# A change to a kernel

A Trainium2 kernel in raw Bass. Each change is traced through the code before it is run; then its result is given, and at the end why.

## The inputs

From the reference program:

~~~python
D_MODEL = 1024
BATCH = 1
SEQ = 1024
DEPTH = 1
DEC_BATCH = 8
DEC_SEQ = 1
PAST_LEN = 8192
PAGE_SIZE = 128
MIX_WIDTH = D_MODEL
SSM_WIDTH = MIX_WIDTH // 2
CONV_WIDTH = MIX_WIDTH - SSM_WIDTH
SSM_GROUP = 16
N_SSM_GROUPS = SSM_WIDTH // SSM_GROUP
SSM_STATE = 64
CONV_K = 3
CONV_HEADS = 8
D_FF = 2816
IN_PROJ_WIDTH = SSM_WIDTH + 3 * CONV_WIDTH
EPS = 1e-6
DT_MIN = 1e-3
DT_MAX = 1e-1
kernel_name = "hymba_s5_shortconv_macaron_step"
~~~

The reference program's inputs, by name, type and shape:

~~~text
x_prompt: float32 [1, 1024, 1024]
x_sample: float32 [8, 1, 1024]
state_ssm_re: float32 [1, 8, 32, 64]
state_ssm_im: float32 [1, 8, 32, 64]
state_conv: float32 [1, 8, 2, 512]
ffn1_norm: float32 [1, 1024]
ffn1_w_gate: float32 [1, 1024, 2816]
ffn1_w_up: float32 [1, 1024, 2816]
ffn1_w_down: float32 [1, 2816, 1024]
mix_norm: float32 [1, 1024]
w_in: float32 [1, 1024, 2048]
ssm_lambda_re: float32 [1, 32, 64]
ssm_lambda_im: float32 [1, 32, 64]
ssm_log_dt: float32 [1, 32]
ssm_b_re: float32 [1, 32, 64, 16]
ssm_b_im: float32 [1, 32, 64, 16]
ssm_c_re: float32 [1, 32, 16, 64]
ssm_c_im: float32 [1, 32, 16, 64]
ssm_d: float32 [1, 512]
ssm_w_glu: float32 [1, 512, 512]
ssm_b_glu: float32 [1, 512]
conv_w: float32 [1, 3, 512]
w_out: float32 [1, 1024, 1024]
ffn2_norm: float32 [1, 1024]
ffn2_w_gate: float32 [1, 1024, 2816]
ffn2_w_up: float32 [1, 1024, 2816]
ffn2_w_down: float32 [1, 2816, 1024]
final_norm: float32 [1024]
~~~

## The kernel

This version passes the check below. Parts that the changes do not touch are left out, as marked.

~~~python
from contextlib import ExitStack
import numpy as np
import concourse.bass as bass
from concourse import mybir
F32 = mybir.dt.float32
F32R = mybir.dt.float32r
ALU = mybir.AluOpType
ACT = mybir.ActivationFunctionType
P = 128
D = 1024
DC = D // P
SEQ = 1024
DEC = 8
S8 = 8
NK = SEQ // S8
NT = SEQ + DEC
TB = 3
TW = NT // TB
QW = TW // 4
XN = TB * DC
FF = 2816
NF = FF // P
W = 512
WC = W // P
G = 32
GP = G // 2
C16 = 16
# ... lines 28 to 37 left out
class Unit:
    def __init__(self, slot, before):
        self.slot, self.before = slot, before
    def full(self, bank):
        return 3 * self.before + bank + 1
    def at(self, step):
        return Unit(self.slot, self.before + step)
def plan():
    units, used, weights, loaded = {}, [0, 0], {}, [0, 0, 0]
    def weigh(name, slot, times=1):
        weights[name] = (slot, loaded[slot])
        loaded[slot] += times
    def add(name, slot, weighted=False, times=1, weights_in=None):
# ... lines 51 to 58 left out
    for j, slot in enumerate((2, 1, 0, 1)):
# ... lines 60 to 85 left out
    weigh("up2_rest", 1, NF - 1)
    used[1] += NF - 1
    weigh("last2", 0)
    return units, weights
UNITS, WEIGHTS = plan()
FIRST_UP = {"1": WEIGHTS["up1"], "2": WEIGHTS["up2_first"]}
UP = {"1": WEIGHTS["up1"][1], "2": WEIGHTS["up2_rest"][1] - 1}
GATE = {"1": WEIGHTS["gate1"][1], "2": WEIGHTS["gate2"][1]}
WEIGHTED = [("u", j) for j in range(WC)]
for _c in range(WC):
    WEIGHTED += [("xc", _c), ("gc", _c), ("gb", _c)]
WEIGHTED += [("glu", j) for j in range(WC)]
DOWN1, DOWNC, DOWNS, DOWN2 = 0, NF, NF + WC, NF + 2 * WC
ND = 2 * NF + 2 * WC
TILES = TB * DC
def down_weights(d):
    special = {NF - 1: "last1", DOWNS + WC - 1: "last_s", ND - 1: "last2"}
    return WEIGHTS[special[d]] if isinstance(d, int) and d in special else (2, d)
# ... lines 104 to 106 left out
def hybrid_trunk(nc, a, o):
    ctx = ExitStack()
    def sb(name, shape, dt=F32, stack=ctx):
        return stack.enter_context(nc.sbuf_tensor(name, shape, dt))
    def sem(name):
        return ctx.enter_context(nc.semaphore(name))
    def dram(name, shape):
        return nc.dram_tensor(name, shape, F32, kind="Internal").ap()
    with ctx:
        HT = sb("HT", [P, DC, NT])
        RAW = sb("RAW", [P, 3, D])
# ... lines 118 to 120 left out
        ONES = sb("ONES", [P, P])
        S = sb("S", [P, NT])
        T = sb("T", [P, NT])
        GAIN = sb("GAIN", [P, 3, DC])
        EPSC = sb("EPSC", [P, 1])
# ... lines 126 to 131 left out
        RQ = sb("RQ", [QW, 2 * TB, 4])
# ... lines 133 to 137 left out
        st = ExitStack()
        XD = sb("XD", [DEC, D], F32, st)
        JUNK = sb("JUNK", [P, D], F32, st)
        st.close()
        WT = sb("WT", [P, GP, 2, P], F32, st)
        st.close()
        HH = sb("HH", [P, 2, NT], F32R)
        HL = sb("HL", [P, 2, NT], F32R)
        st = ExitStack()
        PROD = sb("PROD", [P, 2, GP, C16], F32, st)
        st.close()
        CARR = sb("CARR", [P, 2, P], F32, st)
# ... lines 150 to 156 stand in the diff
        st.close()
        CS = sb("CS", [P, 2, P], F32, st)
        st.close()
        ST1 = sb("ST1", [P, 2, GP, GP], F32, st)
# ... lines 161 to 166 stand in the diff
        Z = sb("Z", [P, 2, 8, YC], F32, st)
        st.close()
        ZH = sb("ZH", [P, WC, NT], F32R, st)
        ZL = sb("ZL", [P, WC, NT], F32R, st)
        st.close()
        XH = sb("XH", [P, DC, NT], F32R)
        XL = sb("XL", [P, DC, NT], F32R)
        st = ExitStack()
# ... lines 175 to 178 left out
        st2 = ExitStack()
# ... lines 180 to 200 left out
        AB = [[ctx.enter_context(nc.psum_tensor(f"bank{s}{b}", [P, 512], F32)) for b in range(3)] for s in range(2)]
        DB = [ctx.enter_context(nc.psum_tensor(f"bank_down{b}", [P, 512], F32)) for b in range(2)]
        UD = dram("u_scratch", [W, NT])
# ... lines 204 to 206 left out
        banks_full = [sem("banks_full_0"), sem("banks_full_1")]
        banks_free = [sem("banks_free_0"), sem("banks_free_1")]
# ... lines 209 to 212 left out
        h_ready = sem("h_ready")
        down_full = sem("down_full")
        down_free = sem("down_free")
        gate_done = sem("gate_done")
        x_in = [sem(f"x_in_{s}") for s in range(S8 + 1)]
# ... lines 218 to 222 left out
        xt_full = sem("xt_full")
        xt_free = sem("xt_free")
# ... lines 225 to 232 stand in the diff
        rt_done = sem("rt_done")
        rcp_done = sem("rcp_done")
# ... lines 235 to 237 left out
        spread_free = sem("spread_free")
        gain_in = sem("gain_in")
        gains_in = sem("gains_in")
# ... lines 241 to 247 left out
        c_done = sem("c_done")
        disc_a = sem("disc_a")
        disc_p = sem("disc_p")
        den_inv = sem("den_inv")
        pool_step = sem("pool_step")
# ... lines 253 to 256 left out
        u_out = [sem(f"u_out_{j}") for j in range(WC)]
# ... lines 258 to 263 left out
        conv_step = sem("conv_step")
# ... lines 265 to 275 left out
        out_full = sem("out_full")
        out_free = sem("out_free")
# ... lines 278 to 285 stand in the diff
            DOWNC + WC - 1: ((AB[0][1], UNITS[("gc", 3)]), (AB[0][2], UNITS[("gc", 3)])),
            DOWNS + WC - 1: ((AB[0][1], UNITS[("glu", 2)]), (AB[0][2], UNITS[("glu", 2)])),
            ND - 1: ((AB[0][2], UNITS["gate2"].at(NF - 1)), (AB[1][2], UNITS["up2"].at(NF - 1))),
# ... lines 289 to 292 left out
        def down_bank(d, t):
# ... lines 294 to 299 left out
            return (DB[n], TILES * d + t - 1) if n < 2 else alone[d][n - 2]
        def x_bank(s):
# ... lines 302 to 318 stand in the diff
            eng.wait_ge(banks_free[unit.slot], 3 * unit.before + bank)
        def last_tile(d):
            return TILES * (d + 1)
# ... lines 322 to 327 left out
        def weights_of(name):
# ... lines 329 to 331 left out
            first = {"u": 0, "xc": W, "gb": 2 * W, "gc": 3 * W}[what] // P
# ... lines 333 to 336 left out
        def _(sp):
            def load(slot, n, src):
                if not (isinstance(n, int) and n == 0):
                    sp.wait_ge(w_split[slot], n)
                dst = RAW[:, slot, :]
                if len(src.shape) == 3:
                    dst = dst.rearrange("p (c m) -> p c m", m=P)[:, 0:src.shape[1]]
# ... lines 344 to 365 left out
            ffn_rest("1", a["ffn1_w_gate"][0], a["ffn1_w_up"][0], a["ffn1_w_down"][0], DOWN1)
            for j in range(3):
# ... lines 368 to 374 stand in the diff
            def store_u(j):
                unit = UNITS[("u", j)]
                sp.wait_ge(banks_free[unit.slot], unit.full(2))
                sp.dma_start(UD[j * P:(j + 1) * P, :], (S, T)[j % 2][:, :]).then_inc(u_out[j], 16)
# ... lines 379 to 388 left out
            ug = UD.rearrange("(g c) n -> c g n", c=C16)
# ... lines 390 to 462 left out
        def _(pe):
# ... lines 464 to 467 left out
            def bank_wait(unit, b):
                if isinstance(unit.before, int) and unit.before == 0:
                    return
                pe.wait_ge(banks_free[unit.slot], 3 * unit.before + b - 2)
            def down_tile(d, par, tb, j):
                slot = down_weights(d)[0]
# ... lines 474 to 479 stand in the diff
                    pe.wait_ge(down_free, free)
                out = out[:, 0:TW]
# ... lines 482 to 487 left out
            def down_block(d, par, tb):
                pe.wait_ge(h_ready, 3 * d + tb + 1)
# ... lines 490 to 511 left out
            def project_two(units, weights, k, after):
                for tb in range(TB):
                    for unit in units:
                        bank_wait(unit, tb)
                    for group in (((0, 1),) if k > 0 and tb < TB - 1 else ((0,), (1,))):
# ... lines 517 to 520 left out
                        for c in range(DC):
                            m = slice(c * P, (c + 1) * P)
                            if group[0] == 0:
                                pe.wait_ge(*low_count(k, DC * tb + c))
                            for n in group:
                                slot = weights[n][0]
                                last = product3(AB[units[n].slot][tb][:, 0:TW], WH[:, slot, m], WL[:, slot, m],
                                                XH[:, c, cols(tb)], XL[:, c, cols(tb)], c == 0, c == DC - 1)
                                if c == DC - 1:
# ... lines 530 to 562 stand in the diff
                if between is not None:
                    between()
                def step(f, par):
                    project(ug.at(f), (0, f + GATE[which]))
                    project(uu.at(f), (1, f + UP[which]), down=(f + (down - 1), par))
                step(1, 0)
                step(2, 1)
                with pe.Fori(1, (NF - 2) // 2) as i:
                    step(i * 2 + 1, 0)
                    step(i * 2 + 2, 1)
                step(NF - 1, 0)
# ... lines 574 to 586 left out
            def x_spread(s):
                m = P if s < S8 else DEC
                bank, earlier = x_bank(s)
                if earlier is not None:
                    pe.wait_ge(spread_free, earlier + 1)
                pe.wait_ge(diag_x, s + 1)
                pe.matmul(bank[:, 0:m], ONES[0:m, :], R[0:m, s * P:s * P + m], start=True, stop=True
                          ).then_inc(spread_full, 1)
            def x_next(transposes, spreads):
                for s in transposes:
# ... lines 597 to 602 stand in the diff
                pe.transpose(DB[0][:, 0:96], PAR[:, :], IDENT[0:96, 0:96]).then_inc(par_full, 1)
                pe.wait_ge(c_in, 64)
                for ri in range(2):
                    if ri == 1:
                        pe.wait_ge(par_free, 1)
# ... lines 608 to 620 stand in the diff
            pe.wait_ge(disc_p, 4)
            for n in range(8):
# ... lines 623 to 627 left out
                last.then_inc(banks_full[unit.slot], 1)
# ... lines 629 to 695 left out
            last.then_inc(banks_full[unit.slot], 3)
# ... lines 697 to 699 left out
            for j in range(WC):
                if j >= 2:
                    pe.wait_ge(down_free, TILES * (DOWNS + j - 2) + 20)
                project(UNITS[("glu", j)], WEIGHTS[("glu", j)], ZH, ZL, WC, x_wait=zw if j == 0 else None)
                if j >= 1:
# ... lines 705 to 711 stand in the diff
            def out_tile(s):
                if s >= 3:
                    pe.wait_ge(out_free, s - 2)
                last_col = (s + 1) * NK if s < S8 else NT
                pe.wait_ge(down_free, TILES * d + DC * -(-last_col // TW))
# ... lines 717 to 730 left out
        def _(act):
            def split_hi(slot, n, k=DC, unit=None, down=None):
                act.wait_ge(raw_full[slot], (n + 1) * 16)
                if unit is not None:
                    act.wait_ge(banks_full[unit.slot], unit.full(2))
                if down is not None:
                    act.wait_ge(down_full, last_tile(down))
                act.activation(WH[:, slot, 0:k * P], RAW[:, slot, 0:k * P], ACT.Copy).then_inc(w_hi[slot], 1)
            def h_hi(d, par, tb, wait):
                act.wait_ge(*wait)
                if not (isinstance(d, int) and d < 2):
                    act.wait_ge(down_full, TILES * (d - 1))
# ... lines 743 to 803 stand in the diff
                def step(f, par):
                    split_hi(1, f + wu, unit=uu.at(f - 1))
# ... lines 806 to 836 left out
            def x_rms(s):
                src, m = (X[:, s, :], P) if s < S8 else (XD[:, :], DEC)
                act.wait_ge(x_in[s], 16)
                if s > 0:
                    act.wait_ge(sq_x, s)
                act.activation(JUNK[0:m, :], src, ACT.Square, accum_out=SS[0:m, s, 0:1]).then_inc(sq_x, 1)
                act.wait_ge(sq_x, s + 1)
                act.activation(RS[0:m, s:s + 1], SS[0:m, s, 0:1], ACT.Sqrt, bias=EPSC[0:m, :], scale=1.0 / D
                               ).then_inc(sqrt_x, 1)
# ... lines 846 to 875 stand in the diff
            act.wait_ge(disc_p, 4)
            norm(1, NF - 1, [UNITS["gate1"].at(NF - 1), UNITS["up1"].at(NF - 1)])
            def evict(unit, tb, dst):
                act.wait_ge(banks_full[unit.slot], unit.full(tb))
                take(act, unit, tb)
                act.activation(dst[:, cols(tb)], AB[unit.slot][tb][:, 0:TW], ACT.Copy).then_inc(banks_free[unit.slot], 1)
            def next_split(name):
                i = WEIGHTED.index(name)
                slot, number = WEIGHTS[name]
# ... lines 885 to 900 stand in the diff
                    next_split(WEIGHTED[j + 2])
            act.wait_ge(down_full, last_tile(DOWN1 + NF - 1))
            for n in range(12):
                unit, b = UNITS[("tab", n // 3)], n % 3
                act.wait_ge(banks_full[unit.slot], unit.full(b))
                take(act, unit, b)
                if n < 8:
                    act.activation(WT[:, 2 * n:2 * n + 2, :, :].rearrange("p g r n -> p (g r n)"), AB[unit.slot][b][:, :],
                                   ACT.Copy).then_inc(banks_free[unit.slot], 1)
# ... lines 910 to 921 left out
            act.wait_ge(banks_full[unit.slot], unit.full(2))
            take(act, unit)
            act.activation(CBT[:, :, :].rearrange("p j n -> p (j n)"), AB[unit.slot][0][:, 0:64], ACT.Copy
                           ).then_inc(banks_free[unit.slot], 3)
            for c in range(WC):
                names = [("xc", c), ("gc", c), ("gb", c)]
                i = WEIGHTED.index(names[0])
                unit = UNITS[names[0]]
                if c == 0:
                    act.wait_ge(u_out[2], 16)
                    act.wait_ge(u_out[3], 16)
                else:
                    act.wait_ge(banks_free[UNITS[("gc", c - 1)].slot], UNITS[("gc", c - 1)].full(2))
                for tb in range(TB):
                    evict(unit, tb, S)
                next_split(WEIGHTED[i + 2])
                next_split(WEIGHTED[i + 3])
                unit = UNITS[("gb", c)]
                if c == 0:
                    act.wait_ge(xs_zero, 1)
                    for n, items in enumerate(V_BANKS):
                        vu, b = UNITS[("v", n // 3)], n % 3
                        act.wait_ge(banks_full[vu.slot], vu.full(b))
# ... lines 945 to 1019 left out
        def _(dve):
            def f(t):
                return t.bitcast(F32)
            def split_lo(slot, n, k=DC, half=None):
                if half is not None:
                    span = slice(half * (D // 2), (half + 1) * (D // 2))
                    dve.wait_ge(w_hi[slot], n + 1)
                    ins = dve.tensor_tensor(WL[:, slot, span], RAW[:, slot, span], f(WH[:, slot, span]), ALU.subtract)
                    if half == 1:
                        ins.then_inc(w_split[slot], 1)
                    return
                dve.wait_ge(w_hi[slot], n + 1)
                dve.tensor_tensor(WL[:, slot, 0:k * P], RAW[:, slot, 0:k * P], f(WH[:, slot, 0:k * P]), ALU.subtract
                                  ).then_inc(w_split[slot], 1)
# ... lines 1034 to 1037 left out
            def add_tile(d, tb, j, scale):
                dve.wait_ge(down_full, TILES * d + DC * tb + j + 1)
# ... lines 1040 to 1045 left out
                ins.then_inc(down_free, 1)
            def add_block(d, tb, scale=0.5, weights=None):
                for j in range(DC):
# ... lines 1049 to 1073 stand in the diff
                    dve.wait_ge(rt_done, n + 1)
                    dve.reciprocal(RQ[:, n, :], RQ[:, n, :]).then_inc(rcp_done, 1)
                    dve.wait_ge(rcp_done, n + 1)
                    for q in range(4):
# ... lines 1078 to 1125 stand in the diff
                if down == 0:
                    parameters()
                step(1, 1)
                if down == 0:
                    dve.wait_ge(disc_p, 2)
                    dve.reciprocal(TMP[:, 12, :], TMP[:, 7, :]).then_inc(den_inv, 1)
                step(2, 0)
                with dve.Fori(1, (NF - 2) // 2) as i:
                    step(i * 2 + 1, 1)
                    step(i * 2 + 2, 0)
                n = NF - 1
# ... lines 1137 to 1143 stand in the diff
            def parameters():
                dve.wait_ge(par_full, 1)
# ... lines 1146 to 1150 left out
                for ri in range(2):
                    dve.wait_ge(par_full, 2 + ri)
                    for g2 in range(2):
                        half = slice(g2 * NS, (g2 + 1) * NS)
                        src = DB[1 - ri][half, :].rearrange("p (g e c) -> p g e c", e=2, c=C16)[:, :, g2, :]
                        dve.tensor_scalar(CA[half, :, ri, 0:C16], src, (1.0, -1.0)[ri], None, ALU.mult).then_inc(c_done, 1)
# ... lines 1157 to 1159 left out
            def x_tile(s):
                for h in range(2):
                    dve.wait_ge(xt_full, 2 * s + h + 1)
# ... lines 1163 to 1200 stand in the diff
                              DT[:, :].rearrange("p (g o) -> p g o", o=1).broadcast_to([32, GP, C16]), ALU.mult
                              ).then_inc(kt_done, 1)
# ... lines 1203 to 1213 left out
            for c in range(WC):
# ... lines 1215 to 1218 left out
                for tb in range(TB):
# ... lines 1220 to 1223 left out
                    if c > 0:
                        dve.wait_ge(h_ready, 3 * (DOWNC + c - 1) + 3)
                    take(dve, gu, tb)
                    dve.tensor_tensor(V[:, cols(tb)], AB[gu.slot][tb][:, 0:TW], S[:, cols(tb)], ALU.mult
                                      ).then_inc(banks_free[gu.slot], 1)
# ... lines 1229 to 1231 left out
                dve.wait_ge(banks_free[gu.slot], gu.full(2))
                if c == 0:
# ... lines 1234 to 1239 stand in the diff
                step_done(dve.tensor_copy(VOUT[:, c, DEC:DEC + 2],
                                          V[:, 6 * NK:SEQ].rearrange("p (s k) -> p s k", k=NK)[:, :, NK - 1]))
# ... lines 1242 to 1246 left out
                tap(T[:, 2 * NK:SEQ], V[:, 0:SEQ - 2 * NK], 0)
                tap(T[:, 0:2 * NK], VPRE[:, :, :].rearrange("p s k -> p (s k)"), 0)
# ... lines 1249 to 1254 stand in the diff
                    dve.tensor_tensor(T[:, cols(tb)], AB[bu.slot][tb][:, 0:TW], T[:, cols(tb)], ALU.mult
                                      ).then_inc(banks_free[bu.slot], 1)
# ... lines 1257 to 1336 left out
        def _(pool):
# ... lines 1338 to 1345 left out
            pool.memset(ONES[:, :], 1.0).then_inc(const_done, 1)
            pool.memset(EPSC[:, :], EPS).then_inc(const_done, 1)
            pool.memset(VOUT[:, :, :], 0.0)
            with nc.allow_non_contiguous_dma(reason="small parameters, channels to partitions"):
                pool.dma_start(GAIN[:, 0, :], a["ffn1_norm"][0].rearrange("(c p) -> p c", p=P)).then_inc(gain_in, 16)
            chain(pool.memset(PAR[:, :], 0.0))
            pool.dma_start(PAR[0:GP, :], a["ssm_lambda_re"][0].rearrange("(g e) p -> g (e p)", e=2)).then_inc(par_in, 16)
# ... lines 1353 to 1367 stand in the diff
                        i, n = DC * tb + c, TB * (k - 1) + tb
                        pool.wait_ge(sq_done, XN * (k - 1) + i + 1)
                        square = lambda j: SQ[:, (j % 3) * TW:(j % 3 + 1) * TW]
                        if c == 1:
                            ins = pool.tensor_tensor(R[:, cols(tb)], square(i - 1), square(i), ALU.add)
                        else:
# ... lines 1374 to 1384 stand in the diff
            for e in range(2):
                pool.tensor_copy(PAR[64:64 + GP, e * NS:(e + 1) * NS],
                                 TMP[64:64 + GP, 0, e:e + 1].broadcast_to([GP, NS])).then_inc(par_set, 1)
            pool.wait_ge(par_set, 3)
            pool.wait_ge(xt_full, 2 * (S8 + 1))
            pool.wait_ge(sq_x, S8 + 1)
            for ri, name in enumerate(("ssm_c_re", "ssm_c_im")):
# ... lines 1392 to 1398 stand in the diff
                pool.dma_start(CW[:, :, :], a["conv_w"][0].rearrange("k (c p) -> p k c", p=P)).then_inc(consts_in, 16)
                pool.dma_start(BG[:, :], a["ssm_b_glu"][0].rearrange("(c p) -> p c", p=P)).then_inc(consts_in, 16)
                pool.dma_start(DT[:, :], a["ssm_d"][0].rearrange("(g n) -> n g", n=32)).then_inc(consts_in, 16)
            for ri, name in enumerate(("ssm_b_re", "ssm_b_im")):
                pool.dma_start(BRAW[:, ri, :, :], a[name][0].rearrange("(g e) p c -> (e p) g c", e=2)).then_inc(b_in, 16)
# ... lines 1404 to 1573 left out
~~~

## The check

Each version is built for the chip and then run in the instruction-level simulator with its race detector on. The run must end, and the outputs must be finite and agree with the reference within bounds. A version can fail by a data race, a semaphore race, a deadlock, NaN or inf, wrong values, a read of memory that it has not written, or a refusal by the build. The simulator fills memory that was never written with NaN and refuses most reads of bytes that still belong to an earlier tile.

## Change 1, to the kernel above

~~~diff
--- before.py
+++ after.py
@@ -150,7 +150,6 @@
         CBUF = sb("CBUF", [16, W], F32, st)
         st.close()
         R = sb("R", [P, NT])
-        V = R
         st = ExitStack()
         BRAW = sb("BRAW", [P, 2, GP, C16], F32, st)
         PAR = sb("PAR", [96, P], F32, st)
@@ -161,6 +160,7 @@
         ST2 = sb("ST2", [P, 2, GP, GP], F32, st)
         st.close()
         SQ = sb("SQ", [P, NT])
+        V = SQ
         st = ExitStack()
         T0 = sb("T0", [P, GP, 2, P], F32, st)
         CB = sb("CB", [P, GP, 2, 2, P], F32, st)
@@ -225,8 +225,11 @@
         par_full = sem("par_full")
         par_free = sem("par_free")
         xn_hi = sem("xn_hi")
-        xn_low = [sem("xn_low_pool"), sem("xn_low_dve")]
-        xn_tmp = sem("xn_tmp")
+        xn_low = sem("xn_low")
+        silu_done = sem("silu_done")
+        gated = sem("gated")
+        v_scaled = sem("v_scaled")
+        z_scaled = sem("z_scaled")
         sq_done = sem("sq_done")
         acc_done = sem("acc_done")
         sums_done = sem("sums_done")
@@ -278,8 +281,8 @@
         block = ctx.enter_context(nc.Block())
         def cols(tb):
             return slice(tb * TW, (tb + 1) * TW)
-        def ring(i):
-            return (S, T)[i % 6 // 3][:, (i % 3) * TW:(i % 3 + 1) * TW]
+        def normed(k, tb):
+            return spread_free, min(3 * (tb + 1), S8 + 1) if k == 0 else S8 + 1 + TB * (k - 1) + tb + 1
         OB = [(AB[0][0], AB[0][1]), (AB[1][0], AB[1][1]), (AB[0][2], AB[1][2])]
         alone = {
             DOWN1 + NF - 1: ((AB[0][1], UNITS["gate1"].at(NF - 1)), (AB[0][2], UNITS["gate1"].at(NF - 1))),
@@ -302,17 +305,8 @@
             if s < 6:
                 return AB[1][1 + s % 2], s - 2 if s >= 2 else None
             return AB[1][2], s - 1
-        def by_dve(i):
-            return i < 5 or i % 3 == 2
-        vector_blocks = sum(map(by_dve, range(XN)))
         def low_count(k, i):
-            mine = sum(map(by_dve, range(i + 1)))
-            if by_dve(i):
-                return xn_low[1], vector_blocks * k + mine
-            return xn_low[0], (XN - vector_blocks) * k + i + 1 - mine
-        def wait_xn(eng, k):
-            eng.wait_ge(*low_count(k, XN - 2))
-            eng.wait_ge(*low_count(k, XN - 1))
+            return xn_low, XN * k + i + 1
         def take(eng, unit, bank=0):
             if isinstance(unit.before, int) and 3 * unit.before + bank == 0:
                 return
@@ -368,7 +362,7 @@
                 load_named(("u", j))
             load(2, DOWNC, down_rows(a["w_out"][0], WC))
             load_named(("u", 3))
-            wait_xn(sp, 1)
+            sp.wait_ge(disc_p, 4)
             for ri, name in enumerate(("state_ssm_re", "state_ssm_im")):
                 sp.dma_start(CARR[:, ri, :], a[name][0].rearrange("b (g e) p -> (b g) (e p)", e=2)).then_inc(carr_in, 16)
             sp.dma_start(CBUF[:, :], a["state_conv"][0].rearrange("b r c -> (b r) c")).then_inc(carr_in, 16)
@@ -474,6 +468,8 @@
                 out, free = down_bank(d, DC * tb + j)
                 if isinstance(d, int) and d == 0 and tb == 0 and j < 2:
                     pe.wait_ge(par_free, 3)
+                elif isinstance(d, int) and d in (DOWNC, DOWN2) and tb == 0 and j < 2:
+                    pe.wait_ge(*normed(1 if d == DOWNC else 2, TB - 1))
                 elif isinstance(free, Unit):
                     pe.wait_ge(banks_free[free.slot], free.full(2))
                 else:
@@ -530,33 +526,33 @@
                                     last.then_inc(banks_full[units[n].slot], 1)
                             if (tb, group[-1], c) in after:
                                 after[tb, group[-1], c]()
-            def norm_sums(free, k, tb):
-                pe.wait_ge(banks_free[free.slot], free.full(tb))
+            def norm_sums(d, k, tb):
+                if tb < 2:
+                    pe.wait_ge(down_free, last_tile(d))
+                else:
+                    pe.wait_ge(spread_free, S8 + 1 + TB * (k - 1) + tb - 1)
                 pe.wait_ge(acc_done, (DC - 1) * (TB * (k - 1) + tb + 1))
                 for q in range(4):
                     at = tb * TW + q * QW
-                    last = pe.matmul(AB[1][tb][0:QW, TW + q:TW + q + 1], R[:, at:at + QW], ONES[:, 0:1],
+                    last = pe.matmul(DB[tb % 2][0:QW, TW + q:TW + q + 1], R[:, at:at + QW], ONES[:, 0:1],
                                      start=True, stop=True)
                 last.then_inc(sums_done, 1)
             def norm_spread(k, tb):
                 for q in range(4):
                     at = tb * TW + q * QW
                     pe.wait_ge(diag_done, 4 * (TB * (k - 1) + tb) + q + 1)
-                    last = pe.matmul(AB[1][tb][:, q * QW:(q + 1) * QW], ONES[0:QW, :], R[0:QW, at:at + QW],
+                    last = pe.matmul(DB[tb % 2][:, q * QW:(q + 1) * QW], ONES[0:QW, :], R[0:QW, at:at + QW],
                                      start=True, stop=True)
                 last.then_inc(spread_full, 1)
-            def last_down(d, free, k):
+            def last_down(d, k):
                 down_start(d)
                 for tb in range(TB):
                     pe.wait_ge(h_ready, 3 * d + tb + 1)
                     for j in range(DC):
                         down_tile(d, d % 2, tb, j)
-                        if tb > 0 and j == 4:
-                            norm_sums(free, k, tb - 1)
-                        if tb == 1 and j == DC - 1:
-                            norm_spread(k, 0)
-                return {(0, 1, 5): lambda: norm_spread(k, 1), (0, 1, 6): lambda: norm_sums(free, k, 2),
-                        (1, 1, 2): lambda: norm_spread(k, 2)}
+                return {(0, 1, 3): lambda: norm_sums(d, k, 0), (1, 1, 1): lambda: norm_spread(k, 0),
+                        (1, 1, 3): lambda: norm_sums(d, k, 1), (2, 0, 3): lambda: norm_spread(k, 1),
+                        (2, 0, 5): lambda: norm_sums(d, k, 2), (2, 1, 7): lambda: norm_spread(k, 2)}
             def ffn(which, down, k, after, between):
                 ug, uu = UNITS["gate" + which], UNITS["up" + which]
                 project_two((ug, uu), (WEIGHTS["gate" + which], FIRST_UP[which]), k, after)
@@ -597,6 +593,8 @@
                     x_transpose(s)
                 for s in spreads:
                     x_spread(s)
+            def spreads_read(n):
+                pe.wait_ge(spread_free, n)
             def parameters():
                 pe.wait_ge(par_set, 3)
                 pe.wait_ge(xt_free, 2 * (S8 + 1))
@@ -608,13 +606,14 @@
                     for q in range(4):
                         last = pe.transpose(DB[1 - ri][:, q * P:(q + 1) * P], CL[:, ri, q, :], IDENT[:, :])
                     last.then_inc(par_full, 1)
-            x_next((0, 1), (0,))
-            x_next((2,), (1,))
-            x_next((3,), (2,))
-            ffn("1", DOWN1, 0, {(0, 0, DC - 1): lambda: x_next((4, 5), (3, 4)), (0, 1, 0): lambda: x_next((), (5,)),
-                                (0, 1, DC - 1): lambda: x_next((6,), ()), (1, 0, 4): lambda: x_next((7,), (6,)),
-                                (1, 0, 6): lambda: x_next((8,), (7,)), (1, 1, 0): lambda: x_next((), (8,))}, parameters)
-            after = last_down(DOWN1 + NF - 1, UNITS["up1"].at(NF - 1), 1)
+            x_next((0, 1, 2), ())
+            ffn("1", DOWN1, 0, {(0, 0, 3): lambda: x_next((3,), (0,)), (0, 0, DC - 1): lambda: x_next((4,), (1,)),
+                                (0, 1, 3): lambda: x_next((5,), (2,)), (0, 1, DC - 1): lambda: x_next((), (3,)),
+                                (1, 0, 1): lambda: x_next((6,), (4,)), (1, 0, 4): lambda: x_next((7,), (5,)),
+                                (1, 0, 6): lambda: x_next((8,), ()), (1, 0, DC - 1): lambda: spreads_read(5), (1, 1, 1): lambda: x_next((), (6,)),
+                                (1, 1, 4): lambda: x_next((), (7,)), (1, 1, DC - 1): lambda: x_next((), (8,)),
+                                (2, 0, DC - 1): lambda: spreads_read(S8 + 1)}, parameters)
+            after = last_down(DOWN1 + NF - 1, 1)
             project_two((UNITS[("u", 0)], UNITS[("u", 1)]), (WEIGHTS[("u", 0)], WEIGHTS[("u", 1)]), 1, after)
             for j in range(2, WC):
                 project(UNITS[("u", j)], WEIGHTS[("u", j)])
@@ -705,7 +704,7 @@
                     down_start(DOWNS + j - 1)
                     for tb in range(TB):
                         down_block(DOWNS + j - 1, (j - 1) % 2, tb)
-            after = last_down(DOWNS + 3, UNITS[("glu", 3)], 2)
+            after = last_down(DOWNS + 3, 2)
             ffn("2", DOWN2, 2, after, None)
             d = DOWN2 + NF - 1
             down_start(d)
@@ -743,61 +742,52 @@
                 act.activation(HH[:, par, cols(tb)], T[:, cols(tb)], ACT.Copy).then_inc(hi_done, 1)
             def upper(k, i):
                 tb, c = divmod(i, DC)
-                act.wait_ge(xn_tmp, XN * k + i + 1)
-                act.activation(XH[:, c, cols(tb)], ring(i), ACT.Copy).then_inc(xn_hi, 1)
+                act.activation(XH[:, c, cols(tb)], HT[:, c, cols(tb)], ACT.Copy, scale=GAIN[:, k, c:c + 1]
+                               ).then_inc(xn_hi, 1)
             def spread(n, columns, src):
                 act.wait_ge(spread_full, n + 1)
                 act.activation(R[:, columns], src, ACT.Copy).then_inc(spread_free, 1)
             def norm(k, d, free_unit):
-                def squares(tb, first, last):
-                    for c in range(first, last):
-                        i = DC * tb + c
-                        act.wait_ge(down_free, TILES * d + DC * tb + c + 1)
-                        if i >= 3:
-                            block, q = divmod(i - 3, DC)
-                            act.wait_ge(acc_done, (DC - 1) * (TB * (k - 1) + block) + max(q, 1))
-                        act.activation(SQ[:, (i % 3) * TW:(i % 3 + 1) * TW], HT[:, c, cols(tb)], ACT.Square
-                                       ).then_inc(sq_done, 1)
+                def squares(tb, c):
+                    i = DC * tb + c
+                    if i >= 3:
+                        block, q = divmod(i - 3, DC)
+                        act.wait_ge(acc_done, (DC - 1) * (TB * (k - 1) + block) + max(q, 1))
+                    act.activation(SQ[:, (i % 3) * TW:(i % 3 + 1) * TW], HT[:, c, cols(tb)], ACT.Square
+                                   ).then_inc(sq_done, 1)
                 def root(tb):
                     n = TB * (k - 1) + tb
                     act.wait_ge(sums_done, n + 1)
-                    act.activation(RQ[:, n, :], AB[1][tb][0:QW, TW:TW + 4], ACT.Sqrt, bias=EPSC[0:QW, :],
+                    act.activation(RQ[:, n, :], DB[tb % 2][0:QW, TW:TW + 4], ACT.Sqrt, bias=EPSC[0:QW, :],
                                    scale=1.0 / D).then_inc(rt_done, 1)
                 def spread_block(tb):
-                    spread(S8 + 1 + TB * (k - 1) + tb, cols(tb), AB[1][tb][:, 0:TW])
-                def uppers(first, last):
-                    for i in range(first, last):
-                        upper(k, i)
-                squares(0, 0, DC)
-                squares(1, 0, 5)
-                root(0)
-                squares(1, 5, DC)
-                squares(2, 0, 1)
-                spread_block(0)
-                squares(2, 1, 5)
-                root(1)
-                squares(2, 5, DC)
+                    spread(S8 + 1 + TB * (k - 1) + tb, cols(tb), DB[tb % 2][:, 0:TW])
                 for u in free_unit:
                     act.wait_ge(banks_full[u.slot], u.full(2))
-                uppers(0, 7)
+                act.wait_ge(gains_in, 32)
+                for tb in range(TB):
+                    for c in range(DC):
+                        i = DC * tb + c
+                        act.wait_ge(down_free, TILES * d + i + 1)
+                        upper(k, i)
+                        squares(tb, c)
+                        if i == 16:
+                            root(0)
+                        if i == 21:
+                            spread_block(0)
+                root(1)
                 spread_block(1)
-                uppers(7, DC)
                 root(2)
-                uppers(DC, DC + 5)
                 spread_block(2)
-                uppers(DC + 5, XN)
             def ffn(which, down):
                 ug, uu = UNITS["gate" + which], UNITS["up" + which]
                 wg, wu = GATE[which], UP[which]
                 def silu(f, blocks=range(TB)):
                     for tb in blocks:
-                        act.wait_ge(banks_full[0], ug.at(f).full(tb))
+                        act.wait_ge(banks_free[0], ug.at(f).full(tb))
                         if not (isinstance(f, int) and f == 0):
                             act.wait_ge(banks_free[1], uu.at(f - 1).full(tb))
-                        else:
-                            take(act, ug, tb)
-                            wait_xn(act, 0 if down == 0 else 2)
-                        act.activation(S[:, cols(tb)], AB[0][tb][:, 0:TW], ACT.Silu).then_inc(banks_free[0], 1)
+                        act.activation(S[:, cols(tb)], T[:, cols(tb)], ACT.Silu).then_inc(silu_done, 1)
                 def uppers(f, par):
                     for tb in range(TB):
                         h_hi(f + down, par, tb, (banks_free[1], uu.at(f).full(tb)))
@@ -846,30 +836,33 @@
             def x_spread(s):
                 m = P if s < S8 else DEC
                 spread(s, slice(s * P, s * P + m), x_bank(s)[0][:, 0:m])
+            def x_upper(tb, last_tile):
+                act.wait_ge(xt_free, 2 * last_tile + 2)
+                for i in range(DC * tb, DC * (tb + 1)):
+                    upper(0, i)
             x_rms(0)
+            split_hi(0, 0)
             x_rms(1)
+            act.wait_ge(gain_in, 16)
+            x_upper(0, 2)
+            split_hi(1, 0)
             x_spread(0)
-            split_hi(0, 0)
-            for s in range(2, 4):
-                x_rms(s)
-                x_spread(s - 1)
-            split_hi(1, 0)
-            for i in range(DC):
-                upper(0, i)
+            x_rms(2)
+            x_rms(3)
+            x_spread(1)
             x_rms(4)
+            x_spread(2)
+            x_upper(1, 5)
             x_rms(5)
             x_spread(3)
             x_spread(4)
+            x_rms(6)
             x_spread(5)
-            for i in range(DC, 2 * DC):
-                upper(0, i)
-            x_rms(6)
             x_rms(7)
             x_rms(8)
+            x_upper(2, 8)
             for s in range(6, S8 + 1):
                 x_spread(s)
-            for i in range(2 * DC, XN):
-                upper(0, i)
             ffn("1", DOWN1)
             split_hi(*WEIGHTS[("u", 0)], down=DOWN1 + NF - 2)
             split_hi(*WEIGHTS[("u", 1)], unit=UNITS["up1"].at(NF - 1))
@@ -885,16 +878,9 @@
                 before = [w for w in WEIGHTED[:i] if WEIGHTS[w][0] == slot]
                 k = WC if name[0] == "glu" else DC
                 split_hi(slot, number, k, unit=UNITS[before[-1]])
+            split_hi(*WEIGHTS[("u", 2)], down=DOWN1 + NF - 1)
             for j in range(WC):
                 unit = UNITS[("u", j)]
-                dst = (S, T)[j % 2]
-                if j >= 2:
-                    act.wait_ge(u_out[j - 2], 16)
-                if j == 0:
-                    split_hi(*WEIGHTS[("u", 2)], down=DOWN1 + NF - 1)
-                    wait_xn(act, 1)
-                for tb in range(TB):
-                    evict(unit, tb, dst)
                 if j == 0:
                     split_hi(2, DOWNC, unit=unit)
                 else:
@@ -1049,25 +1035,11 @@
                     add_tile(d, tb, j, scale)
                     if weights is not None and j in (2, 6):
                         split_lo(*weights, half=0 if j == 2 else 1)
-            def scaled(k, i):
-                tb, c = divmod(i, DC)
-                if i >= 6:
-                    dve.wait_ge(*low_count(k, i - 6))
-                dve.scalar_tensor_tensor(ring(i), HT[:, c, cols(tb)], GAIN[:, k, c:c + 1], R[:, cols(tb)], ALU.mult,
-                                         ALU.mult).then_inc(xn_tmp, 1)
             def lower(k, i):
                 tb, c = divmod(i, DC)
                 dve.wait_ge(xn_hi, XN * k + i + 1)
-                dve.tensor_tensor(XL[:, c, cols(tb)], ring(i), f(XH[:, c, cols(tb)]), ALU.subtract
-                                  ).then_inc(xn_low[1], 1)
-            def normalised(k, tb, after={}):
-                for i in range(DC * tb, DC * (tb + 1) + 1):
-                    if i < DC * (tb + 1):
-                        scaled(k, i)
-                    if i > DC * tb and by_dve(i - 1):
-                        lower(k, i - 1)
-                    if i in after:
-                        after[i]()
+                dve.scalar_tensor_tensor(XL[:, c, cols(tb)], HT[:, c, cols(tb)], GAIN[:, k, c:c + 1],
+                                         f(XH[:, c, cols(tb)]), ALU.mult, ALU.subtract).then_inc(xn_low, 1)
             def norm(k, d, scale, splits=()):
                 def diagonals(tb):
                     n = TB * (k - 1) + tb
@@ -1078,48 +1050,65 @@
                         at = tb * TW + q * QW
                         dve.tensor_scalar(R[0:QW, at:at + QW], IDENT[0:QW, 0:QW], RQ[:, n, q:q + 1], None, ALU.mult
                                           ).then_inc(diag_done, 1)
+                for name in splits:
+                    split_lo(*WEIGHTS[name])
                 for tb in range(TB):
                     for j in range(DC):
+                        i = DC * tb + j
                         add_tile(d, tb, j, scale)
                         if tb == 0 and j in (1, 3) and k == 1:
                             h_lo(d, 1, (j + 1) // 2)
-                        if tb == 1 and j == 5:
+                        if i >= 2:
+                            lower(k, i - 2)
+                        if i == 19:
                             diagonals(0)
-                    if tb == 0:
-                        for name in splits:
-                            split_lo(*WEIGHTS[name])
-                dve.wait_ge(h_ready, 3 * d + 3)
-                dve.wait_ge(gains_in, 32)
-                for tb in range(TB):
-                    dve.wait_ge(spread_free, S8 + 1 + TB * (k - 1) + tb + 1)
-                    normalised(k, tb, {5: lambda: diagonals(1)} if tb == 0 else {})
-                    if tb == 0:
-                        diagonals(2)
+                lower(k, XN - 2)
+                lower(k, XN - 1)
+                diagonals(1)
+                diagonals(2)
             def ffn(which, down):
                 ug, uu = UNITS["gate" + which], UNITS["up" + which]
                 wg, wu = GATE[which], UP[which]
+                silus = 0 if down == 0 else 3 * NF
+                def gate_scaled(n, tb):
+                    dve.wait_ge(banks_full[0], ug.at(n).full(tb))
+                    if isinstance(n, int) and n == 0:
+                        take(dve, ug, tb)
+                        dve.wait_ge(*normed(0 if down == 0 else 2, tb))
+                    else:
+                        dve.wait_ge(h_ready, 3 * (n + (down - 1)) + tb + 1)
+                    dve.tensor_tensor(T[:, cols(tb)], AB[0][tb][:, 0:TW], R[:, cols(tb)], ALU.mult
+                                      ).then_inc(banks_free[0], 1)
+                def silu_scaled(n, tb):
+                    dve.wait_ge(silu_done, 3 * n + (silus + tb + 1))
+                    dve.tensor_tensor(S[:, cols(tb)], S[:, cols(tb)], R[:, cols(tb)], ALU.mult).then_inc(gated, 1)
                 def mul(n, tb):
                     if isinstance(n, int) and n == 0:
                         take(dve, uu, tb)
                     dve.wait_ge(banks_full[1], uu.at(n).full(tb))
-                    dve.wait_ge(banks_free[0], ug.at(n).full(tb))
-                    if not (isinstance(n, int) and n == 0):
-                        dve.wait_ge(h_ready, 3 * (n + (down - 1)) + tb + 1)
-                    else:
-                        wait_xn(dve, 0 if down == 0 else 2)
+                    dve.wait_ge(gated, 3 * n + (silus + tb + 1))
                     dve.tensor_tensor(T[:, cols(tb)], AB[1][tb][:, 0:TW], S[:, cols(tb)], ALU.mult
                                       ).then_inc(banks_free[1], 1)
                 def step(n, par):
                     split_lo(1, n + wu)
                     split_lo(2, n + (down - 1))
                     for tb in range(TB):
+                        gate_scaled(n, tb)
+                    for tb in range(TB):
                         add_block(n + (down - 1), tb, weights=(0, n + (wg + 1)) if tb == 1 else None)
+                        if tb == 0:
+                            for b in range(TB):
+                                silu_scaled(n, b)
                         mul(n, tb)
                     for tb in range(TB):
                         h_lo(n + down, par, tb)
                 for tb in range(TB):
-                    if tb == 2:
+                    gate_scaled(0, tb)
+                    if tb == 1:
                         split_lo(0, wg + 1)
+                for tb in range(TB):
+                    silu_scaled(0, tb)
+                for tb in range(TB):
                     mul(0, tb)
                 for tb in range(TB):
                     h_lo(down, 0, tb)
@@ -1137,7 +1126,12 @@
                 split_lo(1, n + wu)
                 split_lo(2, n + down - 1)
                 for tb in range(TB):
+                    gate_scaled(n, tb)
+                for tb in range(TB):
                     add_block(n + down - 1, tb, weights=WEIGHTS["last" + which] if tb == 1 else None)
+                    if tb == 0:
+                        for b in range(TB):
+                            silu_scaled(n, b)
                     mul(n, tb)
                     if tb == 1:
                         h_lo(n + down, 1, 0)
@@ -1163,38 +1157,61 @@
                     m = P if s < S8 else DEC
                     dve.tensor_copy(HT[:, 4 * h:4 * h + 4, s * P:s * P + m],
                                     DB[h][:, 0:4 * m].rearrange("p (c n) -> p c n", n=m)).then_inc(xt_free, 1)
+            def x_diagonal(s):
+                m = P if s < S8 else DEC
                 dve.wait_ge(sqrt_x, s + 1)
                 dve.reciprocal(RS[0:m, s:s + 1], RS[0:m, s:s + 1]).then_inc(rcp_x, 1)
                 dve.wait_ge(rcp_x, s + 1)
                 dve.tensor_scalar(R[0:m, s * P:s * P + m], IDENT[0:m, 0:m], RS[0:m, s:s + 1], None, ALU.mult
                                   ).then_inc(diag_x, 1)
-            def x_scaled(tb, last_tile):
-                if tb == 0:
-                    dve.wait_ge(gain_in, 16)
-                dve.wait_ge(spread_free, last_tile + 1)
-                dve.wait_ge(xt_free, 2 * last_tile + 2)
-                normalised(0, tb)
+            def x_lower(tb, first, last):
+                for c in range(first, last):
+                    lower(0, DC * tb + c)
             x_tile(0)
+            split_lo(0, 0)
             x_tile(1)
-            split_lo(0, 0)
-            for s in range(2, 4):
-                x_tile(s)
-            x_scaled(0, 2)
+            x_tile(2)
+            x_diagonal(0)
+            dve.wait_ge(gain_in, 16)
+            x_lower(0, 0, 3)
+            x_diagonal(1)
+            x_lower(0, 3, 6)
+            x_tile(3)
+            x_lower(0, 6, DC)
             x_tile(4)
+            x_diagonal(2)
+            x_diagonal(3)
             x_tile(5)
-            x_scaled(1, 5)
+            x_diagonal(4)
+            x_lower(1, 0, 4)
+            x_diagonal(5)
+            x_lower(1, 4, DC)
             x_tile(6)
             x_tile(7)
             x_tile(8)
-            x_scaled(2, 8)
+            x_diagonal(6)
+            x_lower(2, 0, 4)
+            x_diagonal(7)
+            x_lower(2, 4, DC)
+            x_diagonal(8)
             ffn("1", DOWN1)
             norm(1, DOWN1 + NF - 1, 0.5, [("u", 0), ("u", 1)])
             def next_lo(name):
                 split_lo(*WEIGHTS[name], WC if name[0] == "glu" else DC)
             for j in range(WC):
+                unit = UNITS[("u", j)]
                 next_lo(WEIGHTED[j + 2])
                 if j == 0:
                     split_lo(2, DOWNC)
+                if j >= 2:
+                    dve.wait_ge(u_out[j - 2], 16)
+                for tb in range(TB):
+                    dve.wait_ge(banks_full[unit.slot], unit.full(tb))
+                    take(dve, unit, tb)
+                    if j == 0:
+                        dve.wait_ge(*normed(1, tb))
+                    dve.tensor_tensor((S, T)[j % 2][:, cols(tb)], AB[unit.slot][tb][:, 0:TW], R[:, cols(tb)], ALU.mult
+                                      ).then_inc(banks_free[unit.slot], 1)
             unit = UNITS[("tab", 3)]
             dve.wait_ge(banks_free[unit.slot], unit.full(2))
             dve.tensor_tensor(DTM[:, :, :], DM[:, :].rearrange("p (o c) -> p o c", o=1).broadcast_to([32, GP, C16]),
@@ -1234,6 +1251,9 @@
                     dve.wait_ge(u_out[3], 16)
                     dve.wait_ge(banks_free[vb.slot], vb.full(2))
                     dve.wait_ge(xs_zero, 1)
+                for n in range(2):
+                    dve.tensor_tensor(V[:, :], V[:, :], R[:, :], ALU.mult).then_inc(v_scaled, 1)
+                    dve.wait_ge(v_scaled, 2 * c + n + 1)
                 step_done(dve.tensor_copy(VPRE[:, :, 1:NK],
                                           V[:, 6 * NK:SEQ].rearrange("p (s k) -> p s k", k=NK)[:, :, 0:NK - 1]))
                 step_done(dve.tensor_copy(VOUT[:, c, 0:DEC], V[:, SEQ:NT]))
@@ -1249,6 +1269,8 @@
                 buf = CBT[:, c, :].rearrange("p (b r) -> p b r", r=2)
                 tap(T[:, SEQ:NT], buf[:, :, 1], 1)
                 tap(T[:, SEQ:NT], buf[:, :, 0], 0)
+                dve.tensor_tensor(T[:, :], T[:, :], R[:, :], ALU.mult).then_inc(z_scaled, 1)
+                dve.wait_ge(z_scaled, c + 1)
                 for tb in range(TB):
                     dve.wait_ge(banks_full[bu.slot], bu.full(tb))
                     take(dve, bu, tb)
@@ -1353,15 +1375,6 @@
             pool.dma_start(PAR[32:32 + GP, :], a["ssm_lambda_im"][0].rearrange("(g e) p -> g (e p)", e=2)
                            ).then_inc(par_in, 16)
             pool.dma_start(TMP[64:64 + GP, 0, 0:2], a["ssm_log_dt"][0].rearrange("(g e) -> g e", e=2)).then_inc(dt_in, 16)
-            def lower(k, first, last):
-                for i in range(first, last):
-                    if by_dve(i):
-                        continue
-                    tb, c = divmod(i, DC)
-                    pool.wait_ge(xn_hi, XN * k + i + 1)
-                    pool.tensor_tensor(XL[:, c, cols(tb)], ring(i), XH[:, c, cols(tb)].bitcast(F32), ALU.subtract
-                                       ).then_inc(xn_low[0], 1)
-                pool.wait_ge(*low_count(k, last - 1 if not by_dve(last - 1) else last - 2))
             def norm(k):
                 for tb in range(TB):
                     for c in range(1, DC):
@@ -1374,11 +1387,9 @@
                             pool.wait_ge(acc_done, (DC - 1) * n + c - 1)
                             ins = pool.tensor_tensor(R[:, cols(tb)], R[:, cols(tb)], square(i), ALU.add)
                         ins.then_inc(acc_done, 1)
-                lower(k, 0, XN)
             pool.wait_ge(w_hi[1], 1)
             pool.tensor_tensor(WL[:, 1, :], RAW[:, 1, :], WH[:, 1, :].bitcast(F32), ALU.subtract).then_inc(w_split[1], 1)
             pool.wait_ge(w_split[1], 1)
-            lower(0, 0, 2 * DC)
             pool.wait_ge(par_in, 32)
             pool.nop().then_inc(par_set, 1)
             pool.wait_ge(dt_in, 16)
@@ -1392,7 +1403,6 @@
                 src = a[name][0].rearrange("(q g) c p -> (g c) q p", q=4)
                 for twice in range(2):
                     pool.dma_start(CL[:, ri, :, twice * NS:(twice + 1) * NS], src).then_inc(c_in, 16)
-            lower(0, 2 * DC, XN)
             with nc.allow_non_contiguous_dma(reason="small parameters, channels to partitions"):
                 for n, name in ((1, "mix_norm"), (2, "ffn2_norm")):
                     pool.dma_start(GAIN[:, n, :], a[name][0].rearrange("(c p) -> p c", p=P)).then_inc(gains_in, 16)
~~~

### Trace

1. Hunks in order.
- Allocation: `V = R` becomes `V = SQ`.
- Semaphores: `xn_low` becomes one semaphore and `xn_tmp` goes; `silu_done`, `gated`, `v_scaled`, `z_scaled` are new.
- `ring` is replaced by `normed`, and `low_count` by `xn_low, XN*k+i+1`.
- SP: before the `CARR`/`CBUF` loads, `wait_xn(sp, 1)` becomes `sp.wait_ge(disc_p, 4)`.
- PE: `down_tile` gets a wait on `normed`; norm sums and spreads move from `AB[1][tb]` to `DB[tb % 2]` and into the following projection; the x schedule changes.
- ACT: `upper` reads `HT` with scale `GAIN`; `norm`, `silu`, the x order and the u eviction change.
- DVE: `lower` is fused; `gate_scaled`, `silu_scaled`, u scaling, `V*R*R` and `T*R` are added; `diagonals(0)` moves to i = 19.
- Pool: its `lower` is removed.

2. Algebra. XH+XL is now HT*GAIN, without the rms factor. `gate_scaled` multiplies the gate by R before Silu. `silu_scaled` multiplies S by R, which supplies the up factor. The u tiles are multiplied by R. V = xc*gc gets R twice, and T gets R once for gb. Every factor is accounted for, provided R holds the factor from its spread to its last reader: all of ffn 1 for k=0, up to `z_scaled` of c=3 for k=1, and all of ffn 2 for k=2.

3. Start, PE against DVE and ACT. PE transposes 0, 1, 2; DVE copies them, and `x_upper(0, 2)` needs `xt_free` 6. PE at (0,0,3) needs `lower` 0 to 3, which DVE issues before `x_tile(3)`. Transpose 3 follows on PE, so `x_tile(3)` proceeds. Middle: spread 4 at (1,0,1) needs `spread_free` 3 (ACT `x_spread(2)`, before `x_upper(1, 5)`) and `diag_x` 5 (DVE, after `x_tile(5)`). Transpose 5 came at (0,1,3). Last: spread 8 needs `spread_free` 8, and ACT's `x_spread(7)` needs only spread 7 at (1,1,4). No cycle here.

4. Do the spread banks clash with the up outputs? Even s below 6 use AB[1][1]; odd s and s ≥ 6 use AB[1][2]. Up block 1 starts after `spreads_read(5)`, up block 2 after `spreads_read(S8 + 1)`. `normed(0, 0)` = 3 spreads covers 384 columns against the 344 needed. Closed by `pe.wait_ge(spread_free, n)`.

5. T and S in ffn. `gate_scaled(n)` overwrites T after `h_ready` 3*(n+down-1)+tb+1, so the earlier h is consumed. Silu waits for `banks_free[0]`, `silu_scaled` for `silu_done`, and `mul` for `gated` before it rewrites T. For ffn 2, `silus` = 66 matches 22 steps of 3. These counts agree.

6. Which bytes is R? The allocation runs: HL on `ctx`; `PROD` on `st`; `st.close()`; `CARR` and `CBUF` on `st`; `st.close()`; `R` on `ctx`. The buffers on the closed stack are released and R takes their base, as HH does over XD/JUNK. CARR is 2*128*4 = 1024 bytes per partition, so it covers R columns 0 to 255. CBUF is 2048 bytes on 16 partitions, columns 256 to 767. R is 4128 bytes.

7. Is the CARR load ordered against R? Before the change, `wait_xn(sp, 1)` held it until DVE's `scaled(1, ...)` had read R for the last time. Now the waits in front are `disc_p` 4 and the program order of the weight loads. `load_named(("u", 3))` goes to slot 1 and waits for `w_split[1]` after u1. DVE makes that split at the head of `norm(1, ...)`: `for name in splits: split_lo(*WEIGHTS[name])`. ACT waits for `disc_p` 4 ahead of its `norm(1, ...)`, so it holds when ACT's part of norm 1 begins. SP may therefore issue `sp.dma_start(CARR[:, ri, :], ...)` as norm 1 begins.

8. Accesses beside it: Pool writes `R[:, cols(0)]` with `square(0)+square(1)` and then accumulates, waiting only for `sq_done` and `acc_done`. Nothing links these to the DMA. The Trainium skill's DMA page gives ordering only through the completion semaphore, and `carr_in` is not waited for on this Pool path. Pool's partial sums in columns 0 to 255 and the DMA write touch the same bytes unordered. This is a data race.

9. PROD lies over R too, and R is now live through ffn 1. The lines that use PROD are left out, so nothing is concluded from it.

10. `V = SQ`: SQ shares its base with BRAW, PAR, CS, ST1 and ST2. The last uses of CS and ST1/ST2 relative to V are left out, so this stays open.

11. Norm 1 progress, d = 21. PE at (0,1,3) runs `norm_sums(d, k, 0)`, whose first wait is `down_free` ≥ `last_tile(21)` = 24*22 = 528. ACT after i = 16 calls `root(0)`, waiting for `sums_done` 1. Hence upper(1,17) is not issued and `xn_hi` stays at 24+17 = 41.

12. DVE at i = 19 issues add_tile 19, bringing `down_free` to 24*21+20 = 524, then `lower(1, 17)` waits for `xn_hi` 42. PE's sums want 528, ACT wants PE, DVE wants ACT. Could another increment raise `down_free`? `add_tile` gives one per tile, and ACT's wait `TILES * d + i + 1` agrees with that count. The cycle is real: a deadlock at the 21st tile's turn. Even past `lower`, `diagonals(0)` would wait for the same root.

13. Which is met first? The deadlock forms after 20 tiles of adds. By then Pool has accumulated block 0 and the start of block 1 in R, all after the u0/u1 splits that release SP. The CARR DMAs need only those splits and earlier loads, so both sides of the race fall before the stall.

14. Norm sums and spreads in DB: tb = 2 reuses DB[0] after `spread_free` 10, and DOWNC's first tiles wait for `normed(1, 2)`. These close. `upper` takes a [P, 1] scale, which the ScalarE page allows.

15. Weighing: two faults stand. The unordered DMA into live R bytes comes earlier and is independent of the stall. The `down_free` 528 cycle would stop the run just afterwards. The forecast is a data race on R against CARR, with the deadlock as the runner-up if the detector did not report first.

Verdict before the run: it fails with a data race (chance of passing: 2 in 100).

### Result

The version failed with a data race.

~~~text
RaceCondition: Single-core race (core 0)
WRITE(PROD) without proper synchronization with prior op READ(R) which is DVE instruction #125, but this WRITE is only synchronized with DVE instructions through #122.
Prior Instruction I-7948 : DVE TensorTensor wait:S[h_ready]>=4 out=[dt.float32@T_set:[[1032, 128], [1, 344]]] in=[dt.float32@bank00_set:[[512, 128], [1, 344]], dt.float32@R_set:[[1032, 128], [1, 344]]] op=AluOpType.mult  update:S[banks_free_0]++1
Current Instruction I-10316 :  PL TensorTensor wait:S[c_done]>=4 out=[dt.float32@PROD_set:[[512, 128], [1, 256]]] in=[dt.float32@BRAW_set:[[512, 128], [1, 256]], dt.float32@TMP_set+144:[[224, 128], [1, 16], [0, 16]]] op=AluOpType.mult  update:S[pool_step]++1
~~~

## Trying a fix

The message sets Pool's WRITE(PROD), I-10316 after c_done>=4, against DVE #125, I-7948, which reads R; Pool is ordered only through DVE #122. With down=0, h_ready>=4 is 3*(n-1)+tb+1 at n=2, tb=0: `gate_scaled(2, 0)`, added by the change. R is now live through ffn 1, and PROD, CARR and CBUF lie under it. Step 9 named this overlap but left it open; steps 7 and 8 found CARR's. R needs bytes of its own. A separate V at R's old base keeps the former overlays and leaves SQ to CS, ST1 and ST2. The CARR load goes back behind norm 1, since Pool's last PROD use is not printed. The cycle of steps 11 and 12 is mended too: block 0's root, diagonals and spread follow the last tile.

~~~diff
--- before.py
+++ after.py
@@ -150,4 +150,5 @@
         CBUF = sb("CBUF", [16, W], F32, st)
         st.close()
+        V = sb("VC", [P, NT])
         R = sb("R", [P, NT])
         st = ExitStack()
@@ -161,5 +162,4 @@
         st.close()
         SQ = sb("SQ", [P, NT])
-        V = SQ
         st = ExitStack()
         T0 = sb("T0", [P, GP, 2, P], F32, st)
@@ -363,5 +363,5 @@
             load(2, DOWNC, down_rows(a["w_out"][0], WC))
             load_named(("u", 3))
-            sp.wait_ge(disc_p, 4)
+            sp.wait_ge(*normed(1, TB - 1))
             for ri, name in enumerate(("state_ssm_re", "state_ssm_im")):
                 sp.dma_start(CARR[:, ri, :], a[name][0].rearrange("b (g e) p -> (b g) (e p)", e=2)).then_inc(carr_in, 16)
@@ -772,8 +772,6 @@
                         upper(k, i)
                         squares(tb, c)
-                        if i == 16:
-                            root(0)
-                        if i == 21:
-                            spread_block(0)
+                root(0)
+                spread_block(0)
                 root(1)
                 spread_block(1)
@@ -1061,8 +1059,7 @@
                         if i >= 2:
                             lower(k, i - 2)
-                        if i == 19:
-                            diagonals(0)
                 lower(k, XN - 2)
                 lower(k, XN - 1)
+                diagonals(0)
                 diagonals(1)
                 diagonals(2)
~~~

PROD, CARR and CBUF no longer share bytes with R, and all 24 adds of a norm can finish before PE's sums are needed; sums, root, diagonals and spread then run in one order on each engine. The new risk is 4128 more bytes per partition, whose total rests on left-out allocations. A further race or cycle in left-out consumers could also appear. The printed counts agree, so passing is somewhat more likely than not. Chance of passing: 56 in 100.

The patched version was refused by the build.

~~~text
AssertionError: ran out of SBUF while allocating tensor BS (dt.float32[128, 16, 2, 128]); need 16384B, have 12448B (base=216896, top=229344)
  line 1578, in kernel: hybrid_trunk(nc, ins, outs)
  line 182, in hybrid_trunk: BS = sb("BS", [P, GP, 2, P], F32, st)
  line 110, in sb: return stack.enter_context(nc.sbuf_tensor(name, shape, dt))
~~~

### A second try, on top of the first

The first try's cause was not tested, for the build refused its patch: BS needs 16384 bytes and has 12448, 3936 short. The separate V cost 4128 bytes, so only 192 were spare at BS. R must stay alone without growth. BRAW and PROD fill 4096 of SQ's 4128 bytes; CS, CARR and CBUF fill 4096 in the next turn, and that load already follows norm 1's last spread. PAR moves 12384 bytes into the HH/HL span, where HL's second half begins; DVE writes that half only after `par_full`. V becomes S, multiplied in place, so S is busy until the taps end: ACT's next xc eviction has to come after them, and here waits for `z_scaled` instead of gc's freed bank. V on SQ would likely meet CS or ST1/ST2 in left-out lines.

~~~diff
--- before.py
+++ after.py
@@ -139,4 +139,6 @@
         XD = sb("XD", [DEC, D], F32, st)
         JUNK = sb("JUNK", [P, D], F32, st)
+        PARGAP = sb("PARGAP", [P, 1048], F32, st)
+        PAR = sb("PAR", [96, P], F32, st)
         st.close()
         WT = sb("WT", [P, GP, 2, P], F32, st)
@@ -144,17 +146,13 @@
         HH = sb("HH", [P, 2, NT], F32R)
         HL = sb("HL", [P, 2, NT], F32R)
-        st = ExitStack()
-        PROD = sb("PROD", [P, 2, GP, C16], F32, st)
-        st.close()
-        CARR = sb("CARR", [P, 2, P], F32, st)
-        CBUF = sb("CBUF", [16, W], F32, st)
-        st.close()
-        V = sb("VC", [P, NT])
+        V = S
         R = sb("R", [P, NT])
         st = ExitStack()
         BRAW = sb("BRAW", [P, 2, GP, C16], F32, st)
-        PAR = sb("PAR", [96, P], F32, st)
+        PROD = sb("PROD", [P, 2, GP, C16], F32, st)
         st.close()
         CS = sb("CS", [P, 2, P], F32, st)
+        CARR = sb("CARR", [P, 2, P], F32, st)
+        CBUF = sb("CBUF", [16, W], F32, st)
         st.close()
         ST1 = sb("ST1", [P, 2, GP, GP], F32, st)
@@ -916,5 +914,5 @@
                     act.wait_ge(u_out[3], 16)
                 else:
-                    act.wait_ge(banks_free[UNITS[("gc", c - 1)].slot], UNITS[("gc", c - 1)].full(2))
+                    act.wait_ge(z_scaled, c)
                 for tb in range(TB):
                     evict(unit, tb, S)
~~~

Allocation returns to the failing version's total, as every overlay stays within 4128 bytes or within HH/HL. R shares no bytes, and `z_scaled` c comes before anything DVE needs from ACT's eviction of xc(c), so the new wait adds no cycle. The risks lie in left-out lines: PROD's last read against `disc_p` 4, CBUF against ST1/ST2, and other uses of V. They leave the odds near even. Chance of passing: 52 in 100.

The patched version passed the check.

The run passed: the build allocates the patched version, and it shows no race or deadlock. It was not run on a chip, and no hunk was tested alone. The patch cures the fault by giving R its own bytes. It gives up `diagonals(0)` among the adds and the early `CARR` load. Moving V from SQ rests on a guess at left-out lines. "every overlay" holds for the moved ones; `T0`, `CB` and `Z` lie under XH/XL.

## Why change 1 failed

The deciding rule comes from the code and the message: two tensors on the same bytes need an order between the last use of one and the first write of the other.

Before the change `scaled` folded R into the activations ahead of ffn 1. R was therefore dead when Pool wrote over its bytes, and the waits already in place were enough. A chip would be harmed: the Trainium skill's overview calls unsynchronised access to one memory a real hazard, and no later step restores the scale factors that ffn 1 still reads.

The trace in hindsight. The forecast named the right kind of failure from another pair: steps 6 to 8 blamed `CARR` against Pool's sums in R, but the message names `PROD` against `gate_scaled`. Step 9 saw that "PROD lies over R too" and stopped, because its use is left out.

Step 15 is false in its count, "two faults stand": it leaves out `PROD`, which comes first, in ffn 1.

The `CARR` race recounts as possible, and so does the cycle of steps 11 and 12. No run showed either; the patched version lacks both, since `CARR` no longer shares bytes with R and block 0's root and diagonals follow the last add. Step 13 understates Pool's progress: ACT issues `squares` through i = 16 before `root(0)`, so Pool can finish block 1 in R before the stall, not only its start; its order of events is unchanged. Step 10's doubt stays unsettled, since the patched version puts V on S.

To carry over. When a change makes a buffer live longer, list every tensor whose released stack bytes it shares and ask for each whether its first write is ordered after the buffer's new last read, even where the writing line is not printed. Then add up the bytes that a separate place would cost.
